# A change to a kernel

A Trainium2 kernel in raw Bass. Each change is traced through the code before it is run; then its result is given, and at the end why.

## The inputs

From the reference program:

~~~python
D_MODEL = 1024
BATCH = 1
SEQ = 256
DEPTH = 1
DEC_BATCH = 8
DEC_SEQ = 8
PAST_LEN = 2048
PAGE_SIZE = 128
D_CONF = D_MODEL
CONF_KERNEL = 31
D_SSM = D_MODEL
SSM_HEAD_DIM = 64
SSM_HEADS = D_SSM // SSM_HEAD_DIM
SSM_GROUPS = 2
SSM_HPG = SSM_HEADS // SSM_GROUPS
SSM_STATE = 128
SSM_CONV = 4
SSD_CHUNK = 128
XBC_DIM = D_SSM + 2 * SSM_GROUPS * SSM_STATE
D_MIX = D_CONF + D_SSM
IN_COLS = 2 * D_CONF + D_SSM + XBC_DIM + SSM_HEADS
MOE_GROUPS = 4
EXPERTS_PER_GROUP = 8
N_EXPERTS = MOE_GROUPS * EXPERTS_PER_GROUP
TOP_K_INNER = 2
D_EXPERT = D_MODEL // 2
EPS = 1e-6
kernel_name = 'hymba_conformer_ssd_hmoe_step'
~~~

The reference program's inputs, by name, type and shape:

~~~text
x_prompt: float32 [1, 256, 1024]
x_sample: float32 [8, 8, 1024]
state_conf_conv: float32 [1, 8, 30, 1024]
state_ssm_conv: float32 [1, 8, 3, 1536]
state_ssm: float32 [1, 8, 16, 64, 128]
ln_mix: float32 [1, 1024]
w_in: float32 [1, 1024, 4624]
conf_dw_w: float32 [1, 31, 1024]
conf_dw_b: float32 [1, 1024]
conf_ln_g: float32 [1, 1024]
conf_ln_b: float32 [1, 1024]
ssm_conv_w: float32 [1, 4, 1536]
ssm_conv_b: float32 [1, 1536]
ssm_dt_bias: float32 [1, 16]
ssm_a_log: float32 [1, 16]
ssm_d: float32 [1, 16]
ssm_norm_g: float32 [1, 1024]
w_out: float32 [1, 2048, 1024]
ln_ffn: float32 [1, 1024]
router_group_w: float32 [1, 1024, 4]
router_group_b: float32 [1, 4]
router_expert_w: float32 [1, 4, 1024, 8]
router_expert_b: float32 [1, 4, 8]
expert_w_gate: float32 [1, 32, 1024, 512]
expert_w_up: float32 [1, 32, 1024, 512]
expert_w_down: float32 [1, 32, 512, 1024]
ln_final: float32 [1024]
~~~

## The kernel

This version passes the check below. Parts that the changes do not touch are left out, as marked.

~~~python
from contextlib import ExitStack
import concourse.bass as bass
from concourse import mybir
ALU = mybir.AluOpType
ACT = mybir.ActivationFunctionType
AX = mybir.AxisListType
F32 = mybir.dt.float32
I32 = mybir.dt.int32
P = 128
D = 1024
KD = D // P
TP = 256
NB, TB = 8, 8
TS = NB * TB
T = TP + TS
TILES = [(0, 128), (128, 128), (256, 64)]
NC = D // P
KW = 31
HIST = KW - 1
SW = 4
SH = SW - 1
H, HD, NS, G = 16, 64, 128, 2
XBC = D + 2 * G * NS
XC_N = XBC // P
C_UA, C_UB, C_Z, C_X, C_DT = 0, D, 2 * D, 3 * D, 3 * D + XBC
SEQ_W = HIST + TB
U_W = HIST + TP + NB * SEQ_W
XSEQ_W = SH + TB
X_W = SH + TP + NB * XSEQ_W
EPS = 1e-6
NE, EG, NG = 32, 8, 4
# ... lines 32 to 37 stand in the diff
UNITS = ["ub0", "ua0", "ub1", "ua1", "x0", "x1", "x2", "z0", "z1", "o0", "o1", "o2", "o3"]
N_MIX = len(UNITS)
# ... lines 40 to 49 stand in the diff
        if c == 0:
            jobs += [(("dtT",), "act")]
        if c == 1:
            jobs += [(("ut", q), "act") for q in range(2)] + [(("us", q), "act") for q in range(2)]
    for c in range(NC):
        jobs += [(("in", "z", c), "act")]
        if c == 1:
            jobs += [(("xtail", q), "act") for q in range(3)] + [(("xs", q), "act") for q in range(3)]
    jobs += [(("mean",), "dve"), (("var",), "act")]
    for r in range(3):
        jobs += [(("xT", r, q), "dve") for q in range(2)] + [(("bT", r), "dve")]
        jobs += [(("acum", r), "dve"), (("cb", r), "dve")]
        jobs += [(("seg", r, q), "dve") for q in range(4)]
# ... lines 63 to 83 left out
JOBS = bank_jobs()
J = {name: n for n, (name, _) in enumerate(JOBS)}
# ... lines 86 to 89 left out
def build(nc, A, O):
    hn_dram = nc.dram_tensor("hn_scratch", (T, D), F32).ap()
    ye_dram = nc.dram_tensor("ye_scratch", (T * 4, D // 2), F32).ap()
    with ExitStack() as ctx:
# ... lines 94 to 96 left out
        def S(name):
            if name not in sems:
                sems[name] = ctx.enter_context(nc.semaphore("s_" + name))
            return sems[name]
        bank = [ctx.enter_context(nc.psum_tensor(f"bank{i}", [P, 512], F32)) for i in range(8)]
        ring = sb("ring", [P, R, UNIT])
        xt = sb("xt", [P, 3, D])
# ... lines 104 to 107 left out
        vv = sb("vv", [P, NC, T])
        xc = sb("xc", [P, XC_N, T])
# ... lines 110 to 112 left out
        ident = sb("ident", [P, P])
        tri = sb("tri", [P, P])
        later = sb("later", [P, P])
        before = sb("before", [P, P])
# ... lines 117 to 120 left out
        par = sb("par", [P, NC, N_PAR])
        spar = sb("spar", [P, XC_N, SW + 1])
        lnmix = sb("lnmix", [P, KD])
        lnffn = sb("lnffn", [P, KD])
        dtb = sb("dtb", [P, H])
        alog = sb("alog", [P, H])
        dsk = sb("dsk", [P, NC])
        xs = sb("xs", [P, XC_N, TS])
# ... lines 129 to 136 left out
        u_seq = u[:, :, HIST + TP:].rearrange("p c (b w) -> p c b w", b=NB)
        ht = ra[:, NC * U_W:].rearrange("p (k t) -> p k t", k=KD)
        xb = rb[:, :].rearrange("p (c t) -> p c t", c=XC_N)
        xb_seq = xb[:, :, SH + TP:].rearrange("p c (b w) -> p c b w", b=NB)
        pst, sst, sstate = yf[0:N_PAR, 0:D], zf[0:SW + 1, 0:XBC], vf[0:NB * SH, 0:XBC]
        cstate = [xcf[0:4 * HIST, D * h:D * h + D] for h in range(2)]
        sig = [yf[:, D + T * b:D + T * b + T] for b in range(2)]
        uac = [yf[:, D + 2 * T + T * b:D + 2 * T + T * b + T] for b in range(1)]
        usc = vv[:, :, TP:T]
        tmp = xtf[:, 0:XC_N * TS]
# ... lines 147 to 159 left out
        hp = ra[:, 3072:4096].rearrange("p (c n) -> p c n", c=NC)
        hpt = ra[:, 4096:5120].rearrange("p (c n) -> p c n", c=NC)
        h0t = [hp, hpt]
        h0 = [ra[:, 5120:6144], ra[:, 6144:7168], xtf[:, D:2 * D], xtf[:, 2 * D:3 * D]]
        h0 = [v.rearrange("p (b n) -> p b n", b=NB) for v in h0]
# ... lines 165 to 205 left out
        def bc(ap, shape):
            return ap.to_broadcast(shape)
        def wait(eng, sem, value):
            if isinstance(value, int) and value <= 0:
                return
            eng.wait_ge(sem, value)
        def wait_apart(eng, sem, value):
            eng.wait_ge(S("ident"), 1)
            eng.wait_ge(sem, value)
        filled = S("filled")
        free = {"act": S("act_read"), "dve": S("dve_read")}
        def take(pe, *name):
            n = J[name]
            if n >= 8:
                pe.wait_ge(free[JOBS[n - 8][1]], RANK[n - 8] + 1)
            return bank[n % 8]
        def got(eng, *name):
            eng.wait_ge(filled, J[name] + 1)
            return bank[J[name] % 8]
# ... lines 225 to 227 left out
        def after_read(eng, *name):
            eng.wait_ge(*read_of(name))
        ring_in = [S(f"ring_in{s}") for s in range(R)]
        def landed(eng, unit):
            n = UNITS.index(unit)
            eng.wait_ge(ring_in[n % R], 16 * (n // R + 1))
            return ring[:, n % R, :]
        slot_pre = [len([n for n in range(N_MIX) if n % R == s]) for s in range(R)]
        u_slot = [(N_MIX + m) % R for m in range(R)]
        ctx.enter_context(nc.allow_non_contiguous_dma(reason="small parameters and state rows"))
        block = ctx.enter_context(nc.Block())
        w_in = A["w_in"][0].rearrange("(p k) c -> p k c", k=KD)
        w_out = A["w_out"][0].rearrange("(c p) n -> p c n", p=P)
        def expert_src(m, e):
            w = [A["expert_w_gate"], A["expert_w_up"], A["expert_w_down"]][m % 3]
            v = w[0, bass.ds(e, 1)].rearrange("e a b -> (e a) b")
# ... lines 244 to 252 stand in the diff
            col = {"ub": C_UB, "ua": C_UA, "x": C_X, "z": C_Z}
            def slot_free(n):
                if n >= R:
                    old = UNITS[n - R]
                    if old == "o3":
                        sp_.wait_ge(filled, J[("outs",)] + 1)
                    elif old[0] == "o":
                        sp_.wait_ge(S("wo_used"), int(old[1]) + 1)
                    else:
                        sp_.wait_ge(filled, J[last[old]] + 1)
            for n, unit in enumerate(UNITS):
                slot_free(n)
                kind, i = unit[:-1], int(unit[-1])
                if kind == "o":
                    dst, src = ring[:, n % R, :].rearrange("p (c n) -> p c n", c=4), w_out[:, 4 * i:4 * i + 4, :]
                else:
# ... lines 269 to 277 stand in the diff
                    sp_.wait_ge(S("gu_done") if m % 3 < 2 else S("dn_done"), 2 * i + b - 1)
                    sp_.dma_start(ring[:, u_slot[m], :], expert_src(m, 2 * i + b)).then_inc(ring_in[u_slot[m]], 16)
            sp_.wait_ge(S("count_ready"), 1)
            over = sp_.value_load(mcount[0:1, 0:1], min_val=0, max_val=T)
            with sp_.If(over > CAP):
                sp_.wait_ge(S("dn_done"), NE)
                with sp_.Fori(0, MAXPASS - 1) as q:
                    with sp_.Fori(0, NE) as e:
                        sp_.wait_ge(S("sl_next"), q * NE + e + 1)
                        for m in range(3):
                            sp_.dma_start(ring[:, m, :], expert_src(m, e)).then_inc(S("sl_w"), 16)
            sp_.wait_ge(S("ye_all"), 1)
            sp_.wait_ge(S("dn_done"), NE)
            ye_tok = ye_dram.rearrange("(t c) n -> t (c n)", c=4)
            for r, (t0, n) in enumerate(TILES):
                sp_.dma_start(ring[0:n, r, 0:2 * D], ye_tok[t0:t0 + n, :]).then_inc(S("ye_in"), 16)
            for r, (t0, n) in enumerate(TILES):
                sp_.wait_ge(S("y_final"), r + 1)
# ... lines 296 to 301 stand in the diff
            def link(ins):
                own[0] += 1
                ins.then_inc(S("pool_own"), 1)
                pool.wait_ge(S("pool_own"), own[0])
# ... lines 306 to 308 left out
            for m in (ident, before, later):
# ... lines 310 to 312 left out
            pool.memset(u[:, :, 0:HIST], 0.0)
            link(pool.memset(xb[:, :, 0:SH], 0.0))
            sel = lambda o, pat, op, fill, base, cm: pool.affine_select(
                out=o, in_=o, compare_op=op, fill=fill, base=base, pattern=pat, channel_multiplier=cm)
            sel(ident[:, :], [[-1, P]], ALU.not_equal, 1.0, 0, 1).then_inc(S("ident"), 1)
# ... lines 318 to 322 left out
            for m in (trib, laterb):
                v = m[:, :].rearrange("p (b i) -> p b i", b=NB)
                link(sel(v, [[-TB, NB], [0, TB]], ALU.is_ge, 0.0, 0, 1))
                link(sel(v, [[TB, NB], [0, TB]], ALU.is_ge, 0.0, TB - 1, -1))
            for half in range(2):
                v = bmask[32 * half:32 * half + 32, :]
                link(sel(v, [[-TB, 4]], ALU.is_ge, 0.0, 0, 1))
                link(sel(v, [[TB, 4]], ALU.is_ge, 0.0, TB - 1, -1))
            pool.memset(dtk[:, :, :], 0.0).then_inc(S("consts"), 1)
            for c in range(NC):
                b = c % 2
                after_read(pool, "in", "a", c)
                pool.tensor_tensor(u[:, c, HIST:HIST + TP], uac[b][:, 0:TP], sig[b][:, 0:TP], ALU.mult)
                link(pool.tensor_tensor(usc[:, c, :], uac[b][:, TP:T], sig[b][:, TP:T], ALU.mult))
                pool.tensor_copy(u_seq[:, c, :, HIST:], usc[:, c, :].rearrange("p (b t) -> p b t", b=NB))\
# ... lines 338 to 400 stand in the diff
            for g in range(NG):
                pool.dma_start(wr[:, :, NG + EG * g:NG + EG * g + EG],
                               A["router_expert_w"][0, g].rearrange("(p k) n -> p k n", k=KD))\
                    .then_inc(S("wr_in"), 16)
            pool.dma_start(rbias[:, 0:NG], A["router_group_b"].to_broadcast([P, NG])).then_inc(S("wr_in"), 16)
# ... lines 406 to 411 stand in the diff
            pool.iota(desc8, [[-1, EG]], base=EG, channel_multiplier=0, allow_small_or_imprecise_dtypes=True)
            pool.iota(tokid, [[P, 3]], base=0, channel_multiplier=1, allow_small_or_imprecise_dtypes=True)
            link(pool.memset(halfrow, 2 * BIG))
            link(pool.memset(halfrow[CAP:P, :], 2 * BIG + 1))
# ... lines 416 to 421 left out
            def carry_wait(w):
                pool.tensor_tensor(wait_word[:, w:w + 1], halfrow, halfrow, ALU.add)
# ... lines 424 to 427 left out
            def scatter_dma(b, sem):
                pool.indirect_dma_start(ye_dram[:, :], bass.IndirectOffsetOnAxis(ap=scur[b][:, 0:1], axis=0),
                                        yo[b], None, bounds_check=4 * T - 1, oob_is_err=False)\
                    .then_inc(sem, 16)
# ... lines 432 to 455 left out
            with pool.If(over > CAP):
                pool.memset(gat[0], 0.0).then_inc(S("sl_next"), 1)
                with pool.Fori(0, MAXPASS - 1) as q:
                    pool.wait_ge(S("sl_idx"), q + 1)
                    carry_wait(2)
                    with pool.Fori(0, NE) as e:
# ... lines 462 to 469 left out
                        pool.wait_ge(S("sl_y"), n + 1)
                        carry_wait(4)
                        scatter_dma(0, S("sl_sc"))
                        pool.wait_ge(S("sl_sc"), 16 * (n + 1))
# ... lines 474 to 482 stand in the diff
            for r, (t0, n) in enumerate(TILES):
                pe.wait_ge(S("xn"), r + 1)
                for q in range(2):
# ... lines 486 to 510 stand in the diff
                pt = take(pe, *name)
                if unit is None:
                    w, m = wdt, H
                else:
                    w, m = landed(pe, unit).rearrange("p (k c) -> p k c", k=KD)[:, :, P * c:P * c + P], P
# ... lines 516 to 523 stand in the diff
            for c in range(XC_N):
                project(("in", "x", c), f"x{c // 4}", c % 4)
                if c == 0:
                    after_read(pe, "in", "dt", 0)
                    pt = take(pe, "dtT")
                    for r, (t0, n) in enumerate(TILES):
                        ins = pe.transpose(pt[0:n, H * r:H * r + H], dtr[:, t0:t0 + n], ident[0:H, 0:H])
                    ins.then_inc(filled, 1)
                if c == 1:
                    pe.wait_ge(S("glu"), NC)
                    for q in range(2):
                        pt = take(pe, "ut", q)
                        for k in range(4):
                            ins = pe.transpose(pt[0:HIST, P * k:P * k + P], u[:, 4 * q + k, TP:TP + HIST],
                                               ident[:, :])
                        ins.then_inc(filled, 1)
                    for q in range(2):
                        pt = take(pe, "us", q)
                        for k in range(4):
                            ins = pe.transpose(pt[0:TS, P * k:P * k + P], usc[:, 4 * q + k, :], ident[:, :])
                        ins.then_inc(filled, 1)
            for c in range(NC):
                project(("in", "z", c), f"z{c // 4}", c % 4)
                if c == 1:
                    after_read(pe, "in", "x", XC_N - 1)
                    for q in range(3):
                        pt = take(pe, "xtail", q)
                        for k in range(4):
                            ins = pe.transpose(pt[0:SH, P * k:P * k + P], xb[:, 4 * q + k, TP:TP + SH], ident[:, :])
                        ins.then_inc(filled, 1)
                    for q in range(3):
                        pt = take(pe, "xs", q)
                        for k in range(4):
                            ins = pe.transpose(pt[0:TS, P * k:P * k + P], xs[:, 4 * q + k, :], ident[:, :])
# ... lines 558 to 563 stand in the diff
            ins.then_inc(filled, 1)
            pe.wait_ge(S("vsq"), 1)
            pt = take(pe, "var")
            for c in range(NC):
                ins = pe.matmul(pt[:, 0:T], ones[:, :], yt[:, c, :], start=c == 0, stop=c == NC - 1)
            ins.then_inc(filled, 1)
            pe.wait_ge(S("xact"), 1)
            for r, (t0, n) in enumerate(TILES):
                m_tri, m_later = (tri, later) if r < 2 else (trib, laterb)
                tt = toks(r)
                for q in range(2):
                    pt = take(pe, "xT", r, q)
                    for k in range(4):
                        ins = pe.transpose(pt[0:n, P * k:P * k + P], xc[:, 4 * q + k, tt], ident[:, :])
# ... lines 578 to 642 left out
            pt = take(pe, "yds")
            for k in range(NC):
                for hh in range(2):
                    hd = 2 * k + hh
                    ins = pe.matmul(pt[64 * hh:64 * hh + 64, TS * k:TS * k + TS],
                                    xdt[0:TS, 2, HD * hd:HD * hd + HD], segs[:, hd, :], start=True, stop=True)
            ins.then_inc(filled, 1)
            pe.wait_ge(S("xw"), 3)
# ... lines 651 to 657 stand in the diff
                        ins = pe.transpose(pt[:, P * k:P * k + P], h0[c % 4][:, 4 * q + k, :], ident[:, :])
                    ins.then_inc(filled, 1)
                for q in range(2):
                    pt = take(pe, "sts", c, q)
# ... lines 662 to 665 left out
                after_read(pe, "h0T", c, 1)
                pt = take(pe, "yos", c)
                for b in range(NB):
                    ins = pe.matmul(pt[:, TB * b:TB * b + TB], h0t[c % 2][:, b, :],
                                    xc[:, NC + G + g, TP + TB * b:TP + TB * b + TB], start=True, stop=True)
# ... lines 671 to 729 left out
            slot_values(take(pe, "slots")).then_inc(filled, 1)
            after_read(pe, "slots")
            pe.wait_ge(free["act"], len([1 for _, who in JOBS if who == "act"]))
# ... lines 733 to 781 left out
            with pe.If(over > CAP):
                pe.wait_ge(S("xgt"), NE + 1)
                pe.wait_ge(S("yo"), NE)
                with pe.Fori(0, MAXPASS - 1) as q:
# ... lines 786 to 788 left out
                    with pe.Fori(0, NE) as e:
# ... lines 790 to 795 left out
                        gate_up(0, ring[:, 0, :], ring[:, 1, :]).then_inc(S("sl_gu"), 1)
                        wait_apart(pe, S("sl_hid"), n + 1)
                        hidden_T(0).then_inc(S("sl_hT"), 1)
                        pe.wait_ge(S("sl_hidt"), n + 1)
# ... lines 800 to 830 stand in the diff
            pt = got(act, "spar")
            act.activation(spar[:, :, :].rearrange("p c r -> p (c r)"), pt[:, 0:60], ACT.Copy)
            act.wait_ge(S("consts"), 1)
            for c in range(XC_N):
                ins = act.activation(xb_seq[:, c, :, 0:SH],
                                     pt[:, 60 + 24 * c:84 + 24 * c].rearrange("p (b t) -> p b t", b=NB), ACT.Copy)
            ins.then_inc(free["act"], 1)
            for h in range(2):
                for q in range(2):
                    pt = got(act, "cst", h, q)
                    for c in range(4):
                        ins = act.activation(u_seq[:, 4 * q + c, 4 * h:4 * h + 4, 0:HIST],
                                             pt[:, 120 * c:120 * c + 120].rearrange("p (b t) -> p b t", b=4), ACT.Copy)
                    ins.then_inc(free["act"], 1)
# ... lines 845 to 854 stand in the diff
            act.wait_ge(S("glu"), NC)
            act.activation(dtr, pt[0:H, 0:T], ACT.Copy).then_inc(free["act"], 1)
            def rows_out(dst, pt, q):
                act.activation(dst[:, 512 * q:512 * q + 512], pt[0:dst.shape[0], :], ACT.Copy)\
                    .then_inc(free["act"], 1)
            for c in range(XC_N):
                pt = got(act, "in", "x", c)
                act.activation(xb[:, c, SH:SH + TP], pt[:, 0:TP], ACT.Copy)
                act.activation(xs[:, c, :], pt[:, TP:T], ACT.Copy).then_inc(free["act"], 1)
                if c == 0:
                    pt = got(act, "dtT")
                    for r in range(3):
                        n = TILES[r][1]
                        ins = act.activation(dtk[0:n, r, :], pt[0:n, H * r:H * r + H], ACT.Copy)
                    ins.then_inc(free["act"], 1)
                if c == 1:
# ... lines 871 to 875 left out
                    act.dma_start(O["new_conf_conv_prompt"][0, 0], ut_rows).then_inc(S("u_out"), 16)
                    for b in range(NB):
                        act.dma_start(O["new_conf_conv_sample"][0, b, HIST - TB:HIST, :],
                                      us_rows[TB * b:TB * b + TB, :]).then_inc(S("u_out"), 16)
            for c in range(NC):
                pt = got(act, "in", "z", c)
                act.activation(zz[:, c, :], pt[:, 0:T], ACT.Silu).then_inc(free["act"], 1)
                if c == 1:
# ... lines 884 to 888 left out
                    act.dma_start(O["new_ssm_conv_prompt"][0, 0], xtail_rows).then_inc(S("x_out"), 16)
                    for t in range(SH):
                        act.dma_start(O["new_ssm_conv_sample"][0, :, t, :], xs_rows[TB - SH + t:TS:TB, :])\
                            .then_inc(S("x_out"), 16)
            act.wait_ge(S("xconv"), XC_N)
            act.wait_ge(S("xconv_s"), 1)
# ... lines 895 to 902 left out
            act.wait_ge(S("x_out"), 16 * (1 + SH))
            act.activation(yt[:, :, :], vv[:, :, :], ACT.Square).then_inc(S("vsq"), 1)
            pt = got(act, "var")
            act.activation(yt[:, 0, :], pt[:, 0:T], ACT.Sqrt, scale=1.0 / D, bias=ssq[:, 7:8]).then_inc(free["act"], 1)
# ... lines 907 to 911 left out
            for r, (t0, n) in enumerate(TILES):
# ... lines 913 to 915 left out
                act.activation(dte[0:n, :], na[0:n, H:2 * H], ACT.Exp, scale=-1.0).then_inc(S("dte"), 1)
# ... lines 917 to 921 left out
                if r == 1:
                    for q in range(2):
                        pt = got(act, "eb", r, q)
                        act.activation(eb[:, 4 * q:4 * q + 4, :], pt[:, :].rearrange("p (c i) -> p c i", c=4), ACT.Exp)\
                            .then_inc(free["act"], 1)
                    for q in range(2):
                        pt = got(act, "hpT", q)
                        act.activation(hpt[:, 4 * q:4 * q + 4, :], pt[:, :].rearrange("p (c i) -> p c i", c=4),
                                       ACT.Copy).then_inc(free["act"], 1)
                if r == 2:
                    act.wait_ge(S("hp_done"), 1)
                    pt = got(act, "eb", r, 0)
                    act.activation(ebs, pt[:, :].rearrange("p (c i) -> p c i", c=NC), ACT.Exp)\
                        .then_inc(free["act"], 1)
            act.wait_ge(S("hp_out"), 16)
            for c in range(NC):
                if c >= 2:
                    act.wait_ge(filled, J[("yos", c - 2)] + 1)
                for q in range(2):
                    pt = got(act, "h0T", c, q)
                    act.activation(h0t[c % 2][:, 4 * q:4 * q + 4, :], pt[:, :].rearrange("p (b n) -> p b n", b=4),
                                   ACT.Copy).then_inc(free["act"], 1)
            act.wait_ge(S("gated"), 1)
            act.activation(sq, yt[:, :, :], ACT.Square).then_inc(S("ysq"), 1)
            for g, name in enumerate(("rms", "rms1")):
                pt = got(act, name)
                act.activation(rs[:, g, :], pt[:, 0:T], ACT.Sqrt, scale=1.0 / (D // G), bias=ssq[:, 7:8])\
                    .then_inc(free["act"], 1)
# ... lines 950 to 957 left out
            act.dma_start(gfin, A["ln_final"].rearrange("(a d) -> a d", a=1).to_broadcast([P, D])).then_inc(S("gfin_in"), 16)
            for r, (t0, n) in enumerate(TILES):
                act.wait_ge(S("hn"), r + 1)
                act.dma_start(hn_dram[t0:t0 + n, :], hn[0:n, r, :]).then_inc(S("hn_out"), 16)
# ... lines 962 to 990 left out
            act.wait_ge(S("keep_out"), 16)
            act.wait_ge(S("u_out"), 16 * (1 + NB))
        @block.vector
        def _(dve):
            own = [0]
            def link(ins):
                own[0] += 1
                ins.then_inc(S("dve_own"), 1)
                dve.wait_ge(S("dve_own"), own[0])
            tt_ = lambda out, a, b, op: dve.tensor_tensor(out, a, b, op)
            stt = lambda out, a, s_, b, op0, op1: dve.scalar_tensor_tensor(out=out, in0=a, scalar=s_, in1=b,
                                                                           op0=op0, op1=op1)
            dve.wait_ge(S("rt"), 1)
            link(dve.reciprocal(rst[:, 3:6], rst[:, 0:3]))
# ... lines 1005 to 1011 stand in the diff
                    v = pt[:, :].rearrange("p (k t) -> p k t", k=4)[:, :, 0:n]
                    tt_(ht[:, 4 * q:4 * q + 4, toks(r)], v,
                        bc(lnmix[:, 4 * q:4 * q + 4].unsqueeze(2), [P, 4, n]), ALU.mult).then_inc(free["dve"], 1)
            def conv(src, dst, w, bias_row, taps, chunks, ready, sem, step):
                n = 0
                for c0 in range(0, chunks, 2):
                    ready(c0 + 1)
                    for k in range(taps):
                        for c in (c0, c0 + 1):
                            v, o = src[:, c, k:k + TP], dst[:, c, 0:TP]
                            if k == 0:
                                ins = dve.tensor_scalar(o, v, w[:, c, 0:1], w[:, c, bias_row:bias_row + 1],
                                                        ALU.mult, ALU.add)
                            else:
                                dve.wait_ge(step, n if k == taps - 1 and c > c0 else n - 1)
                                ins = stt(o, v, w[:, c, k:k + 1], o, ALU.mult, ALU.add)
                            if k < taps - 1:
                                ins.then_inc(step, 1)
                                n += 1
                            else:
                                ins.then_inc(sem, 1)
            after_read(dve, "par")
            conv(u, vv, par, R_DWB, KW, NC, lambda c: dve.wait_ge(S("glu"), c + 1), S("conv"), S("tap"))
            after_read(dve, "dtT")
            dve.wait_ge(S("ssm_in"), 16 * 5)
            dve.wait_ge(S("consts"), 1)
            link(tt_(dtk[:, :, :], dtk[:, :, :], bc(dtb[:, :].unsqueeze(1), [P, 3, H]), ALU.add))
            d48 = dtk[:, :, :].rearrange("p r h -> p (r h)")
# ... lines 1040 to 1045 stand in the diff
            link(tt_(sp[:, 1, :], sp[:, 1, :], sp[:, 2, :], ALU.mult))
            link(tt_(sp[:, 2, :], sp[:, 1, :], sp[:, 1, :], ALU.mult))
            link(dve.tensor_scalar(sp[:, 3, :], sp[:, 2, :], 1.0 / 17, None, ALU.mult))
            for k in (15, 13, 11, 9, 7, 5, 3):
                link(stt(sp[:, 3, :], sp[:, 3, :], 1.0 / k, sp[:, 2, :], ALU.add, ALU.mult))
            link(stt(sp[:, 3, :], sp[:, 3, :], 1.0, sp[:, 1, :], ALU.add, ALU.mult))
            link(dve.tensor_scalar(sp[:, 4, :], d48, 0.0, None, ALU.max))
            link(stt(d48, sp[:, 3, :], 2.0, sp[:, 4, :], ALU.mult, ALU.add))
            stt(dta[:, :, :], dtk[:, :, :], -1.0, bc(alog[:, :].unsqueeze(1), [P, 3, H]), ALU.mult, ALU.mult)\
                .then_inc(S("dta"), 1)
            pt = got(dve, "mean")
            stt(vv[:, :, :], bc(pt[:, 0:T].unsqueeze(1), [P, NC, T]), -1.0 / D, vv[:, :, :], ALU.mult, ALU.add)\
                .then_inc(free["dve"], 1)
            after_read(dve, "mean")
            dve.sem_inc(S("v_mean"), 1)
            after_read(dve, "var")
            link(dve.reciprocal(yt[:, 0, :], yt[:, 0, :]))
            tt_(vv[:, :, :], vv[:, :, :], bc(yt[:, 0:1, :], [P, NC, T]), ALU.mult).then_inc(S("v_norm"), 1)
            dve.wait_ge(S("v_norm"), 1)
            dve.wait_ge(S("x_out"), 16 * (1 + SH))
            for r, (t0, n) in enumerate(TILES):
                sg, m_tri = (seg, tri) if r < 2 else (segs, trib)
                for q in range(2):
                    pt = got(dve, "xT", r, q)
                    tt_(xdt[0:n, r, 512 * q:512 * q + 512].rearrange("p (h c) -> p h c", h=8),
                        pt[0:n, :].rearrange("p (h c) -> p h c", h=8),
                        bc(dtk[0:n, r, 8 * q:8 * q + 8].unsqueeze(2), [n, 8, HD]), ALU.mult).then_inc(free["dve"], 1)
                pt = got(dve, "bT", r)
                dve.tensor_copy(bt[0:n, r, :], pt[0:n, 0:G * NS]).then_inc(free["dve"], 1)
                pt = got(dve, "acum", r)
                dve.tensor_scalar(na[0:n, :], pt[0:n, 0:2 * H], -1.0, None, ALU.mult).then_inc(free["dve"], 1)
                pt = got(dve, "cb", r)
                tt_(cbm[0:n, :, 0:n], pt[0:n, 0:2 * P].rearrange("p (g i) -> p g i", g=G)[:, :, 0:n],
                    bc(m_tri[0:n, 0:n].unsqueeze(1), [n, G, n]), ALU.mult).then_inc(free["dve"], 1)
                after_read(dve, "cb", r)
                for q in range(4):
# ... lines 1082 to 1086 left out
                    ins.then_inc(free["dve"], 1)
                dve.wait_ge(S("dte"), r + 1)
                if r > 0:
                    dve.wait_ge(filled, J[("st", r - 1, 1)] + 1)
                tt_(xw[0:n, :].rearrange("p (h c) -> p h c", h=H), xdt[0:n, r, :].rearrange("p (h c) -> p h c", h=H),
                    bc(dte[0:n, :].unsqueeze(2), [n, H, HD]), ALU.mult).then_inc(S("xw"), 1)
# ... lines 1093 to 1098 left out
                if r == 1:
                    after_read(dve, "eb", 1, 1)
                    for q in range(2):
                        pt = got(dve, "yo", q)
                        tt_(yt[:, 4 * q:4 * q + 4, toks(r)], c4(pt), eb[:, 4 * q:4 * q + 4, :], ALU.mult)\
                            .then_inc(free["dve"], 1)
                    after_read(dve, "yo", 1)
                if r < 2:
                    for q in range(2):
# ... lines 1108 to 1110 left out
                        ins.then_inc(free["dve"], 1)
                    for q in range(2):
# ... lines 1113 to 1120 left out
                        ins.then_inc(free["dve"], 1)
                    if r == 1:
                        after_read(dve, "st", 1, 1)
                        dve.sem_inc(S("hp_done"), 1)
            dve.wait_ge(filled, J[("yd", 1, 1)] + 1)
# ... lines 1126 to 1128 left out
            dve.tensor_copy(yt[:, :, TP:T], pt[:, :].rearrange("p (c i) -> p c i", c=NC)).then_inc(free["dve"], 1)
            after_read(dve, "yds")
            after_read(dve, "eb", 2, 0)
            for c in range(NC):
                for q in range(2):
# ... lines 1134 to 1139 left out
                    ins.then_inc(free["dve"], 1)
                after_read(dve, "sts", c, 1)
                dve.sem_inc(S("h0_new"), 1)
# ... lines 1143 to 1145 left out
                tt_(ebs[:, c, :], ebs[:, c, :], pt[:, 0:TS], ALU.mult).then_inc(free["dve"], 1)
# ... lines 1147 to 1160 left out
            dve.wait_ge(S("x_again"), 48)
            for r in range(2):
                for q in range(2):
                    pt = got(dve, "out", r, q)
                    v = xt[:, r, 512 * q:512 * q + 512]
                    tt_(v, v, pt[:, :], ALU.add).then_inc(free["dve"], 1)
                after_read(dve, "out", r, 1)
                dve.sem_inc(S("x2"), 1)
# ... lines 1169 to 1172 left out
            ins.then_inc(free["dve"], 1)
            after_read(dve, "outs")
            dve.sem_inc(S("x2"), 1)
# ... lines 1176 to 1180 left out
            for r, (t0, n) in enumerate(TILES):
                for q in range(2):
                    pt = got(dve, "h2", r, q)
                    v = pt[:, :].rearrange("p (k t) -> p k t", k=4)[:, :, 0:n]
                    tt_(h2t[:, 4 * q:4 * q + 4, toks(r)], v,
                        bc(lnffn[:, 4 * q:4 * q + 4].unsqueeze(2), [P, 4, n]), ALU.mult).then_inc(free["dve"], 1)
# ... lines 1187 to 1190 left out
            tt_(lg[0:TS, 2, :], pt[0:TS, 72:108], rbias[0:TS, :], ALU.add).then_inc(free["dve"], 1)
# ... lines 1192 to 1229 left out
            tt_(aa, e1, e2, ALU.add).then_inc(S("chosen"), 1)
            pt = got(dve, "rank")
            dve.tensor_copy(pos, pt[:, 0:3 * NE].rearrange("p (r n) -> p r n", r=3))
            dve.tensor_copy(cnt, pt[:, 3 * NE:4 * NE]).then_inc(free["dve"], 1)
# ... lines 1234 to 1256 left out
            slot_indices(got(dve, "slots")).then_inc(free["dve"], 1)
            after_read(dve, "slots")
            dve.sem_inc(S("idx"), 1)
# ... lines 1260 to 1304 left out
            for r, (t0, n) in enumerate(TILES):
                link(tt_(xt[0:n, r, :], xt[0:n, r, :], ring[0:n, r, 0:D], ALU.add))
                tt_(xt[0:n, r, :], xt[0:n, r, :], ring[0:n, r, D:2 * D], ALU.add).then_inc(S("x3"), 1)
# ... lines 1308 to 1326 left out
    arrays, ins, outs = {}, {}, {}
# ... lines 1328 to 1330 left out
        ins[name] = nc.dram_tensor(f"in_{name}", a.shape, mybir.dt.from_np(a.dtype), kind="ExternalInput").ap()
# ... lines 1332 to 1336 left out
~~~

## The check

Each version is built for the chip and then run in the instruction-level simulator with its race detector on. The run must end, and the outputs must be finite and agree with the reference within bounds. A version can fail by a data race, a semaphore race, a deadlock, NaN or inf, wrong values, a read of memory that it has not written, or a refusal by the build. The simulator fills memory that was never written with NaN and refuses most reads of bytes that still belong to an earlier tile.

## Change 1, to the kernel above

~~~diff
--- before.py
+++ after.py
@@ -32,6 +32,7 @@
 FE = 512
 CAP = 64
 MAXPASS = T // CAP
+NC_POOL = 5
 BIG = 8192.0
 R = 6
 UNIT = 4096
@@ -40,10 +41,12 @@
 R_DWB, R_LNG, R_LNB, R_NG, N_PAR = KW, KW + 1, KW + 2, KW + 3, KW + 4
 def bank_jobs():
     jobs = [(("xt", r, q), "dve") for r in range(3) for q in range(2)]
-    jobs += [(("par",), "act"), (("spar",), "act")]
-    jobs += [(("cst", h, q), "act") for h in range(2) for q in range(2)]
     for c in range(NC):
-        jobs += [(("in", "b", c), "act"), (("in", "a", c), "act")]
+        jobs += [(("in", "b", c), "act")]
+        if c == 0:
+            jobs += [(("par",), "act"), (("spar",), "act")]
+            jobs += [(("cst", h, q), "act") for h in range(2) for q in range(2)]
+        jobs += [(("in", "a", c), "act")]
     jobs += [(("in", "dt", 0), "act")]
     for c in range(XC_N):
         jobs += [(("in", "x", c), "act")]
@@ -244,9 +247,13 @@
             return v.rearrange("(p k) f -> p (k f)", p=P)
         @block.sync
         def _(sp_):
-            for r, (t0, n) in enumerate(TILES):
+            def load_x(r, sem):
+                t0, n = TILES[r]
                 src = A["x_prompt"][0, t0:t0 + n, :] if r < 2 else A["x_sample"].rearrange("b t d -> (b t) d")
-                sp_.dma_start(xt[0:n, r, :], src).then_inc(S("x_in"), 16)
+                sp_.dma_start(xt[0:n, r, :], src).then_inc(sem, 16)
+            for r in range(3):
+                load_x(r, S(f"x_in{r}"))
+            sp_.dma_start(lnmix[:, :], A["ln_mix"].rearrange("a (p k) -> (a p) k", k=KD)).then_inc(S("mix_in"), 16)
             last = {"ub0": ("in", "a", 3), "ua0": ("in", "a", 3), "ub1": ("in", "a", 7), "ua1": ("in", "a", 7),
                     "x0": ("in", "x", 3), "x1": ("in", "x", 7), "x2": ("in", "x", 11),
                     "z0": ("in", "z", 3), "z1": ("in", "z", 7)}
@@ -269,9 +276,50 @@
                     c0 = col[kind] + 512 * i
                     dst, src = ring[:, n % R, :].rearrange("p (k c) -> p k c", k=KD), w_in[:, :, c0:c0 + 512]
                 sp_.dma_start(dst, src).then_inc(ring_in[n % R], 16)
-            for m in range(R):
+                if n == 1:
+                    ld = lambda dst, src: sp_.dma_start(dst, src).then_inc(S("par_in"), 16)
+                    ld(pst[0:KW, :], A["conf_dw_w"][0])
+                    for row, name in ((R_DWB, "conf_dw_b"), (R_LNG, "conf_ln_g"), (R_LNB, "conf_ln_b"),
+                                      (R_NG, "ssm_norm_g")):
+                        ld(pst[row:row + 1, :], A[name])
+                    ld(sst[0:SW, :], A["ssm_conv_w"][0])
+                    ld(sst[SW:SW + 1, :], A["ssm_conv_b"])
+                    ld(sstate, A["state_ssm_conv"][0].rearrange("b t c -> (b t) c"))
+                    for h in range(2):
+                        ld(cstate[h], A["state_conf_conv"][0, 4 * h:4 * h + 4].rearrange("b t c -> (b t) c"))
+            def first_expert_unit(m):
                 slot_free(N_MIX + m)
                 sp_.dma_start(ring[:, u_slot[m], :], expert_src(m, m // 3)).then_inc(ring_in[u_slot[m]], 16)
+            pair = lambda t, c: t[0, :, 2 * c:2 * c + 2].rearrange("b h p n -> (h p) b n")
+            def h0_load(c):
+                sp_.dma_start(h0[c % 4], pair(A["state_ssm"], c)).then_inc(S(f"h0_in{c % 4}"), 16)
+            sp_.wait_ge(S("conv"), NC)
+            sp_.wait_ge(S("conv_s"), 1)
+            sp_.wait_ge(S("conv_s2"), 1)
+            sp_.wait_ge(filled, J[("in", "z", NC - 1)] + 1)
+            for c in range(2):
+                h0_load(c)
+            sp_.wait_ge(S("x_out"), 16 * (1 + SH))
+            for c in range(2, 4):
+                h0_load(c)
+            first_expert_unit(0)
+            first_expert_unit(1)
+            sp_.wait_ge(S("hp_done"), 1)
+            sp_.dma_start(O["new_ssm_prompt"][0, 0].rearrange("(c h) p n -> (h p) c n", c=NC), hp)\
+                .then_inc(S("hp_out"), 16)
+            for c in range(NC):
+                sp_.wait_ge(S("h0_new"), c + 1)
+                sp_.dma_start(pair(O["new_ssm_sample"], c), h0[c % 4]).then_inc(S(f"h0_out{c % 4}"), 16)
+                if c + 4 < NC:
+                    sp_.wait_ge(S(f"h0_out{c % 4}"), 16)
+                    h0_load(c + 4)
+            for k in range(2, 4):
+                sp_.wait_ge(S(f"h0_out{k}"), 32)
+            sp_.wait_ge(filled, J[("sts", NC - 1, 1)] + 1)
+            for r in range(3):
+                load_x(r, S("x_again"))
+            for m in range(2, R):
+                first_expert_unit(m)
             with sp_.Fori(1, NE // 2) as i:
                 for m in range(R):
                     b = m // 3
@@ -296,6 +344,9 @@
                 dst = O["y_prompt"][0, t0:t0 + n, :] if r < 2 else O["y_sample"].rearrange("b t d -> (b t) d")
                 sp_.dma_start(dst, xt[0:n, r, :]).then_inc(S("y_out"), 16)
             sp_.wait_ge(S("y_out"), 48)
+            sp_.wait_ge(S("hp_out"), 16)
+            for k in range(4):
+                sp_.wait_ge(S(f"h0_out{k}"), 32)
         @block.gpsimd
         def _(pool):
             own = [0]
@@ -338,63 +389,20 @@
                     .then_inc(S("glu"), 1)
             pool.wait_ge(S("glu"), NC)
             pool.wait_ge(*read_of(("cst", 1, 1)))
-            w4 = lambda w, k, n: bc(w[:, :, k:k + 1].unsqueeze(3), [P, n, NB, TB])
-            acc = vv[:, :, TP:T].rearrange("p c (b t) -> p c b t", b=NB)
-            tmp4 = tmp[:, 0:NC * TS].rearrange("p (c b t) -> p c b t", c=NC, b=NB)
+            w4 = lambda w, k, n: bc(w[:, 0:n, k:k + 1].unsqueeze(3), [P, n, NB, TB])
+            acc = vv[:, 0:NC_POOL, TP:T].rearrange("p c (b t) -> p c b t", b=NB)
+            tmp4 = tmp[:, 0:NC_POOL * TS].rearrange("p (c b t) -> p c b t", c=NC_POOL, b=NB)
             pool.wait_ge(filled, J[("us", 1)] + 1)
-            link(pool.tensor_tensor(acc, u_seq[:, :, :, 0:TB], w4(par, 0, NC), ALU.mult))
-            link(pool.tensor_tensor(acc, acc, w4(par, R_DWB, NC), ALU.add))
+            link(pool.tensor_tensor(acc, u_seq[:, 0:NC_POOL, :, 0:TB], w4(par, 0, NC_POOL), ALU.mult))
+            link(pool.tensor_tensor(acc, acc, w4(par, R_DWB, NC_POOL), ALU.add))
             for k in range(1, KW):
-                link(pool.tensor_tensor(tmp4, u_seq[:, :, :, k:k + TB], w4(par, k, NC), ALU.mult))
+                link(pool.tensor_tensor(tmp4, u_seq[:, 0:NC_POOL, :, k:k + TB], w4(par, k, NC_POOL), ALU.mult))
                 ins = pool.tensor_tensor(acc, acc, tmp4, ALU.add)
                 if k < KW - 1:
                     link(ins)
                 else:
                     ins.then_inc(S("conv_s"), 1)
             pool.wait_ge(S("conv_s"), 1)
-            after_read(pool, "in", "x", XC_N - 1)
-            link(pool.tensor_copy(xb_seq[:, :, :, SH:], xs[:, :, :].rearrange("p c (b t) -> p c b t", b=NB)))
-            acc = xc[:, :, TP:T].rearrange("p c (b t) -> p c b t", b=NB)
-            tmp4 = tmp.rearrange("p (c b t) -> p c b t", c=XC_N, b=NB)
-            pool.wait_ge(S("u_out"), 16 * (1 + NB))
-            link(pool.tensor_tensor(acc, xb_seq[:, :, :, 0:TB], w4(spar, 0, XC_N), ALU.mult))
-            link(pool.tensor_tensor(acc, acc, w4(spar, SW, XC_N), ALU.add))
-            for k in range(1, SW):
-                link(pool.tensor_tensor(tmp4, xb_seq[:, :, :, k:k + TB], w4(spar, k, XC_N), ALU.mult))
-                ins = pool.tensor_tensor(acc, acc, tmp4, ALU.add)
-                if k < SW - 1:
-                    link(ins)
-                else:
-                    ins.then_inc(S("xconv_s"), 1)
-            pool.wait_ge(S("xconv_s"), 1)
-            def h0_load(c):
-                for b in range(NB):
-                    pool.dma_start(h0[c % 4][:, b, :], A["state_ssm"][0, b, 2 * c:2 * c + 2].rearrange(
-                        "h p n -> (h p) n")).then_inc(S(f"h0_in{c % 4}"), 16)
-            pool.wait_ge(S("conv"), NC)
-            pool.wait_ge(filled, J[("in", "z", NC - 1)] + 1)
-            for c in range(2):
-                h0_load(c)
-            pool.wait_ge(S("x_out"), 16 * (1 + SH))
-            for c in range(2, 4):
-                h0_load(c)
-            pool.wait_ge(S("hp_done"), 1)
-            pool.dma_start(O["new_ssm_prompt"][0, 0].rearrange("(c h) p n -> (h p) c n", c=NC), hp)\
-                .then_inc(S("hp_out"), 16)
-            for c in range(NC):
-                pool.wait_ge(S("h0_new"), c + 1)
-                for b in range(NB):
-                    pool.dma_start(O["new_ssm_sample"][0, b, 2 * c:2 * c + 2].rearrange("h p n -> (h p) n"),
-                                   h0[c % 4][:, b, :]).then_inc(S(f"h0_out{c % 4}"), 16)
-                if c + 4 < NC:
-                    pool.wait_ge(S(f"h0_out{c % 4}"), 16 * NB)
-                    h0_load(c + 4)
-            for k in range(2, 4):
-                pool.wait_ge(S(f"h0_out{k}"), 2 * 16 * NB)
-            pool.wait_ge(filled, J[("sts", NC - 1, 1)] + 1)
-            for r, (t0, n) in enumerate(TILES):
-                src = A["x_prompt"][0, t0:t0 + n, :] if r < 2 else A["x_sample"].rearrange("b t d -> (b t) d")
-                pool.dma_start(xt[0:n, r, :], src).then_inc(S("x_again"), 16)
             pool.wait_ge(S("gated"), 1)
             pool.dma_start(wr[:, :, 0:NG], A["router_group_w"][0].rearrange("(p k) n -> p k n", k=KD))\
                 .then_inc(S("wr_in"), 16)
@@ -406,6 +414,8 @@
             pool.dma_start(rbias[:, NG:], A["router_expert_b"].rearrange("a g e -> a (g e)").to_broadcast([P, NE]))\
                 .then_inc(S("wr_in"), 16)
             pool.wait_ge(S("y_done"), 1)
+            for k in range(2):
+                pool.wait_ge(S(f"h0_out{k}"), 32)
             pool.iota(slotno[:, :].rearrange("p (a s) -> p a s", a=2), [[0, 2], [1, CAP]], base=0,
                       channel_multiplier=0, allow_small_or_imprecise_dtypes=True)
             pool.iota(desc4, [[-1, NG]], base=NG, channel_multiplier=0, allow_small_or_imprecise_dtypes=True)
@@ -474,9 +484,6 @@
                         carry_wait(5)
                         pool.memset(gcur[1], 0).then_inc(S("sl_next"), 1)
             pool.memset(gat[0], 0.0).then_inc(S("ye_all"), 1)
-            pool.wait_ge(S("hp_out"), 16)
-            for k in range(4):
-                pool.wait_ge(S(f"h0_out{k}"), 2 * 16 * NB)
         @block.tensor
         def _(pe):
             pe.wait_ge(S("ident"), 1)
@@ -486,25 +493,6 @@
                     pt = take(pe, "xt", r, q)
                     for k in range(4):
                         ins = pe.transpose(pt[:, P * k:P * k + n], xt[0:n, r, 4 * q + k:D:KD], ident[0:n, 0:n])
-                    ins.then_inc(filled, 1)
-            pe.wait_ge(S("par_in"), 16 * 11)
-            pt = take(pe, "par")
-            for c in range(NC):
-                ins = pe.transpose(pt[:, N_PAR * c:N_PAR * (c + 1)], pst[:, P * c:P * c + P],
-                                   ident[0:N_PAR, 0:N_PAR])
-            ins.then_inc(filled, 1)
-            pt = take(pe, "spar")
-            for c in range(XC_N):
-                pe.transpose(pt[:, 5 * c:5 * c + 5], sst[:, P * c:P * c + P], ident[0:5, 0:5])
-                ins = pe.transpose(pt[:, 60 + 24 * c:84 + 24 * c], sstate[:, P * c:P * c + P], ident[0:24, 0:24])
-            ins.then_inc(filled, 1)
-            for h in range(2):
-                for q in range(2):
-                    pt = take(pe, "cst", h, q)
-                    for c in range(4):
-                        cc = 4 * q + c
-                        ins = pe.transpose(pt[:, 120 * c:120 * c + 120], cstate[h][:, P * cc:P * cc + P],
-                                           ident[0:120, 0:120])
                     ins.then_inc(filled, 1)
             pe.wait_ge(*read_of(("xt", 2, 1)))
             def project(name, unit, c):
@@ -516,8 +504,30 @@
                 for k in range(KD):
                     ins = pe.matmul(pt[0:m, 0:T], w[:, k, :], ht[:, k, :], start=k == 0, stop=k == KD - 1)
                 ins.then_inc(filled, 1)
+            def parameters_T():
+                pe.wait_ge(S("par_in"), 16 * 10)
+                pt = take(pe, "par")
+                for c in range(NC):
+                    ins = pe.transpose(pt[:, N_PAR * c:N_PAR * (c + 1)], pst[:, P * c:P * c + P],
+                                       ident[0:N_PAR, 0:N_PAR])
+                ins.then_inc(filled, 1)
+                pt = take(pe, "spar")
+                for c in range(XC_N):
+                    pe.transpose(pt[:, 5 * c:5 * c + 5], sst[:, P * c:P * c + P], ident[0:5, 0:5])
+                    ins = pe.transpose(pt[:, 60 + 24 * c:84 + 24 * c], sstate[:, P * c:P * c + P], ident[0:24, 0:24])
+                ins.then_inc(filled, 1)
+                for h in range(2):
+                    for q in range(2):
+                        pt = take(pe, "cst", h, q)
+                        for c in range(4):
+                            cc = 4 * q + c
+                            ins = pe.transpose(pt[:, 120 * c:120 * c + 120], cstate[h][:, P * cc:P * cc + P],
+                                               ident[0:120, 0:120])
+                        ins.then_inc(filled, 1)
             for c in range(NC):
                 project(("in", "b", c), f"ub{c // 4}", c % 4)
+                if c == 0:
+                    parameters_T()
                 project(("in", "a", c), f"ua{c // 4}", c % 4)
             pe.wait_ge(S("wdt_in"), 16)
             project(("in", "dt", 0), None, 0)
@@ -558,6 +568,7 @@
                         ins.then_inc(filled, 1)
             pe.wait_ge(S("conv"), NC)
             pe.wait_ge(S("conv_s"), 1)
+            pe.wait_ge(S("conv_s2"), 1)
             pt = take(pe, "mean")
             for c in range(NC):
                 ins = pe.matmul(pt[:, 0:T], ones[:, :], vv[:, c, :], start=c == 0, stop=c == NC - 1)
@@ -651,7 +662,7 @@
             pe.wait_ge(S("bm"), 1)
             for c in range(NC):
                 g = c // 4
-                pe.wait_ge(S(f"h0_in{c % 4}"), 16 * NB * (c // 4 + 1))
+                pe.wait_ge(S(f"h0_in{c % 4}"), 16 * (c // 4 + 1))
                 for q in range(2):
                     pt = take(pe, "h0T", c, q)
                     for k in range(4):
@@ -800,31 +811,24 @@
                         down(0, ring[:, 2, :]).then_inc(S("sl_dn"), 1)
         @block.scalar
         def _(act):
-            ld = lambda dst, src, sem="par_in": act.dma_start(dst, src).then_inc(S(sem), 16)
-            ld(pst[0:KW, :], A["conf_dw_w"][0])
-            for row, name in ((R_DWB, "conf_dw_b"), (R_LNG, "conf_ln_g"), (R_LNB, "conf_ln_b"), (R_NG, "ssm_norm_g")):
-                ld(pst[row:row + 1, :], A[name])
-            ld(sst[0:SW, :], A["ssm_conv_w"][0])
-            ld(sst[SW:SW + 1, :], A["ssm_conv_b"])
-            ld(sstate, A["state_ssm_conv"][0].rearrange("b t c -> (b t) c"))
-            for h in range(2):
-                ld(cstate[h], A["state_conf_conv"][0, 4 * h:4 * h + 4].rearrange("b t c -> (b t) c"))
-            ld(lnmix[:, :], A["ln_mix"].rearrange("a (p k) -> (a p) k", k=KD))
-            row = lambda name, n: A[name][0:1, :].to_broadcast([P, n])
-            ld(dtb[:, :], row("ssm_dt_bias", H), "ssm_in")
-            ld(alog[:, :], row("ssm_a_log", H), "ssm_in")
-            for hh in range(2):
-                ld(dsk[64 * hh:64 * hh + 64, :], A["ssm_d"][0:1, hh:H:2].to_broadcast([HD, NC]), "ssm_in")
-            ld(lnffn[:, :], A["ln_ffn"].rearrange("a (p k) -> (a p) k", k=KD), "ssm_in")
-            act.dma_start(O["new_conf_conv_sample"][0, :, 0:HIST - TB, :], A["state_conf_conv"][0, :, TB:HIST, :])\
-                .then_inc(S("keep_out"), 16)
-            act.wait_ge(S("x_in"), 48)
             act.wait_ge(S("eps"), 1)
             for r, (t0, n) in enumerate(TILES):
+                act.wait_ge(S(f"x_in{r}"), 16)
                 act.activation(yf[0:n, D:2 * D], xt[0:n, r, :], ACT.Square, accum_out=ssq[0:n, r:r + 1])\
                     .then_inc(S("sq"), 1)
                 act.wait_ge(S("sq"), r + 1)
             act.activation(rst[:, 0:3], ssq[:, 0:3], ACT.Sqrt, scale=1.0 / D, bias=ssq[:, 7:8]).then_inc(S("rt"), 1)
+            ld = lambda dst, src: act.dma_start(dst, src).then_inc(S("ssm_in"), 16)
+            row = lambda name, n: A[name][0:1, :].to_broadcast([P, n])
+            ld(dtb[:, :], row("ssm_dt_bias", H))
+            ld(alog[:, :], row("ssm_a_log", H))
+            for hh in range(2):
+                ld(dsk[64 * hh:64 * hh + 64, :], A["ssm_d"][0:1, hh:H:2].to_broadcast([HD, NC]))
+            ld(lnffn[:, :], A["ln_ffn"].rearrange("a (p k) -> (a p) k", k=KD))
+            act.dma_start(O["new_conf_conv_sample"][0, :, 0:HIST - TB, :], A["state_conf_conv"][0, :, TB:HIST, :])\
+                .then_inc(S("keep_out"), 16)
+            pt = got(act, "in", "b", 0)
+            act.activation(sig[0], pt[:, 0:T], ACT.Sigmoid).then_inc(free["act"], 1)
             pt = got(act, "par")
             act.activation(par[:, :, :].rearrange("p c r -> p (c r)"), pt[:, 0:NC * N_PAR], ACT.Copy)\
                 .then_inc(free["act"], 1)
@@ -845,10 +849,11 @@
             act.dma_start(wdt, w_in[:, :, C_DT:C_DT + H]).then_inc(S("wdt_in"), 16)
             for c in range(NC):
                 b = c % 2
-                pt = got(act, "in", "b", c)
-                if c >= 2:
-                    act.wait_ge(S("glu"), c - 1)
-                act.activation(sig[b], pt[:, 0:T], ACT.Sigmoid).then_inc(free["act"], 1)
+                if c > 0:
+                    pt = got(act, "in", "b", c)
+                    if c >= 2:
+                        act.wait_ge(S("glu"), c - 1)
+                    act.activation(sig[b], pt[:, 0:T], ACT.Sigmoid).then_inc(free["act"], 1)
                 pt = got(act, "in", "a", c)
                 act.activation(uac[b], pt[:, 0:T], ACT.Copy).then_inc(free["act"], 1)
             pt = got(act, "in", "dt", 0)
@@ -1005,7 +1010,7 @@
             for r, (t0, n) in enumerate(TILES):
                 dve.tensor_scalar(xt[0:n, r, :], xt[0:n, r, :], rst[0:n, 3 + r:4 + r], None, ALU.mult)\
                     .then_inc(S("xn"), 1)
-            dve.wait_ge(S("par_in"), 16 * 11)
+            dve.wait_ge(S("mix_in"), 16)
             for r, (t0, n) in enumerate(TILES):
                 for q in range(2):
                     pt = got(dve, "xt", r, q)
@@ -1040,6 +1045,27 @@
             stt(sp[:, 0, :], d48, -1.0, d48, ALU.mult, ALU.max).then_inc(S("dt_abs"), 1)
             dve.wait_ge(S("u_out"), 16 * (1 + NB))
             conv(xb, xc, spar, SW, SW, XC_N, lambda c: after_read(dve, "in", "x", c), S("xconv"), S("xtap"))
+            link(dve.tensor_copy(xb_seq[:, :, :, SH:], xs[:, :, :].rearrange("p c (b t) -> p c b t", b=NB)))
+            seqs = lambda t, c: t[:, c, TP:T].rearrange("p (b t) -> p b t", b=NB)
+            def conv_seqs(src, dst, w, bias_row, taps, chunks, sem, step):
+                n = 0
+                for k in range(taps):
+                    for c in chunks:
+                        v, o = src[:, c, :, k:k + TB], seqs(dst, c)
+                        if k == 0:
+                            ins = dve.tensor_scalar(o, v, w[:, c, 0:1], w[:, c, bias_row:bias_row + 1],
+                                                    ALU.mult, ALU.add)
+                        else:
+                            dve.wait_ge(step, n - len(chunks) + 1)
+                            ins = stt(o, v, w[:, c, k:k + 1], o, ALU.mult, ALU.add)
+                        ins.then_inc(step, 1)
+                        n += 1
+                dve.wait_ge(step, n)
+                dve.sem_inc(sem, 1)
+            dve.wait_ge(filled, J[("us", 1)] + 1)
+            after_read(dve, "cst", 1, 1)
+            conv_seqs(u_seq, vv, par, R_DWB, KW, range(NC_POOL, NC), S("conv_s2"), S("stap"))
+            conv_seqs(xb_seq, xc, spar, SW, SW, range(XC_N), S("xconv_s"), S("xstap"))
             dve.wait_ge(S("dt_exp"), 1)
             link(dve.tensor_scalar(sp[:, 2, :], sp[:, 1, :], 2.0, None, ALU.add))
             link(dve.reciprocal(sp[:, 2, :], sp[:, 2, :]))
~~~

### Trace

1. The hunks in order.
- `NC_POOL = 5`; `bank_jobs` moves par, spar and four cst jobs behind `("in","b",0)`.
- Sync: x loads on `x_in0..2`, lnmix on `mix_in`, ten parameter loads after unit 1, h0 loads and stores, `hp_out`, `x_again`; expert units split 2 + 4; tail waits.
- Pool: sample convolution cut to chunks 0-4; xconv_s block and h0 traffic removed; waits on `h0_out0/1` added before the iotas.
- PE: parameter transposes move into `parameters_T`; `conv_s2` wait; `h0_in` count 16.
- ACT: loads leave, a per-tile `x_in` wait, sigmoid 0 ahead of par.
- DVE: `mix_in`; a copy into `xb_seq`; `conv_seqs` for u chunks 5-7 and all 12 xb chunks.

2. Bank numbering. xt is 0-5, in-b0 6, par 7, spar 8, cst 9-12, in-a0 13, in-b1 14. PE takes in that order: project b, `parameters_T`, project a. ACT reads b0, par, spar, cst, a0; its loop skips b for c=0 through `if c > 0`. spar (bank 0) waits for dve rank 0, cst for ranks 1-4, a0 (bank 5) for rank 5, and b1 (bank 6) for the ACT read of b0. Every one of those reads comes earlier in its reader's stream. The lines that fill `RANK` are left out; that name is not edited.

3. Parameter count: dw_w 1, four rows, conv_w, conv_b, sstate, two cstate = 10, against `16 * 10`. lnmix left that semaphore, and its reader waits for `mix_in` 16. Could sync stall before issuing them? Units 0 and 1 have n < R, so `slot_free` does nothing. Unit 6 waits for in-a3, after those loads are issued. No cycle.

4. Do parameter staging buffers get overwritten sooner? pst is `yf[..., 0:D]`; the Square output and sig[0] lie at D and above. sstate lies in vf rows 0-23 and is read by the spar transposes. DVE's first write to vv waits for glu >= 2, which follows the ACT read of in-a0, after spar on ACT's FIFO. cstate lies in xcf, which ACT and DVE write only after the cst transposes. sig[0] overlaps Square's output, both on ACT, with `sq` waited between. Closed.

5. ACT's start: each Square waits for its own `x_in{r}` 16, one DMA per semaphore, so no other increment can stand in. ssm_in is dtb, alog, two dsk and lnffn = 5, equal to `16 * 5` on DVE.

6. DVE sample convolution of u. Chunks are 5, 6, 7. For k=0, n runs 0-2. At k=1, c=5, n=3: wait 1, so the write of chunk 5 is complete. n=4 waits 2, n=5 waits 3. In the middle, k=15, c=5, n=45 waits 43; instruction 42 is the previous one on chunk 5. Last is n=92, wait 91; then `wait_ge(step, 93)` precedes `sem_inc`. The Trainium skill says a same-engine read-after-write needs a wait; it is there.
With 12 chunks: n=12 waits 1, n=47 waits 36, final wait 48. Each accumulator is complete before its next read.

7. Inputs of that convolution. u_seq history is ACT's work in cst, closed by `after_read(dve, "cst", 1, 1)`. Its new samples come from pool under `glu`, and DVE waited for glu 8 in `conv`. The destination vv[:, 5:8, TP:T] is also usc. Its readers are pool's copy (glu) and PE's transposes, closed by `J[("us", 1)] + 1`. Pool's convolution writes only chunks 0-4, so the two engines' accumulators do not meet. par was waited for.

8. xb: the copy reads xs, written by ACT before its in-x increment; `conv` ended on in-x 11. The copy is linked, so it is complete before the k=0 reads. xb_seq's first three columns are written before ACT's in-x reads. The destination xc had a u_out guard on pool; DVE has `wait_ge(S("u_out"), 16 * (1 + NB))` before both xb convolutions. The earlier prompt convolution touches columns below SH+TP = 259, so the copy does not disturb it. Operands are SBUF float32, with at most three free dimensions in the copy, and a [P,1] scalar and two free dimensions in the convolution: legal for VectorE.

9. Is there a cycle? ACT waits for `xconv_s` after z7 and, by the DVE order, supplies `dt_exp` later (those ACT lines are left out). DVE issues both `conv_seqs` before waiting for `dt_exp`. It needs us,1 and in-x 11, which PE fills before z; their ACT reads also precede the `xconv_s` wait. PE waits for `conv_s2` only before mean. The DVE mean read comes later. No cycle.

10. h0 addresses. U_W is 30+256+304 = 590, so u ends at 4720 and ht covers 4720-7280. h0[0] and h0[1] at 5120-7168 lie inside ht. Its last reader is z7's matmul, waited for by sync. h0[2] and h0[3] are xtf 1024-3072; sync waits for x_out. Pool formerly waited for u_out too. Is that lost? Sync waits for `conv_s2`, raised by DVE after its own u_out wait, so u_out is implied. Pool's tmp is now xtf 0-320 and ends with `conv_s`, also waited for.

11. h0 counts: one DMA per pair. PE wants 16 for c<4, 32 for c>=4. Sync at c=0 stores, waits for h0_out0 = 16, loads c=4. At c=4 it stores with no reload; the total is 32. The view `b h p n -> (h p) b n` merges h stride 8192 over p stride 128 with 64 rows, so dim 0 is one step of 128; the SBUF side has partitions in dim 0. Both sides move 1024 elements per partition. The reload follows `h0_new` and the completed store.

12. x_again overwrites xtf. Sync waits for h0_out2/3 = 32, the last sts, and earlier x_out and conv_s. h0_out0/1 concern ra; pool waits for both at 32 before the iotas. What else rewrites ra 5120-7168 depends on omitted aliases; DVE's later work still waits for `x_again`. The base leaves the same point in omitted lines, so this is an open question, not a finding.

13. hp spans ra 3072-4096, over u chunks 5 and 6. Their new reader is DVE, which waited for its steps before writing hp; pool now reads only up to 2950, and mean follows conv_s. Closed.

14. Expert units. m=0 is n=13, old z0; m=1 is n=14, old z1: both are filled by z7. m=2..4 wait for wo_used 1..3 and m=5 for outs. `x_again` is issued before them, so DVE's additions can proceed, and PE reaches outs without those additions. Sync's hp_done and h0_new waits need no later sync DMA: the h0 loads and the hp store are already issued. Pool's later `gated` wait gives the router loads their order after yos; where wr lies is omitted.

15. Weighing: every printed count, bank and alias closes. The riskiest new access is the h0[2]/h0[3] load from sync into xtf, behind `sp_.wait_ge(S("x_out"), 16 * (1 + SH))`. What remains is a possible race in ra through omitted aliases. The forecast is that the version passes.

Verdict before the run: it passes the check (chance of passing: 80 in 100).

### Result

The version passed the check.

## Why change 1 passed

A near version read memory that it had not written, or went out of bounds:

~~~text
RuntimeError: Attempt to read data for psum tensor bank5 (id: 6) accessed memory that's partially uninitialized
~~~

From that version to this one (the hunks that bear on the fault; 4 others are left out):

~~~diff
--- before.py
+++ after.py
@@ -502,26 +505,28 @@
                     ins = pe.matmul(pt[0:m, 0:T], w[:, k, :], ht[:, k, :], start=k == 0, stop=k == KD - 1)
                 ins.then_inc(filled, 1)
+            def parameters_T():
+                pe.wait_ge(S("par_in"), 16 * 10)
+                pt = take(pe, "par")
+                for c in range(NC):
+                    ins = pe.transpose(pt[:, N_PAR * c:N_PAR * (c + 1)], pst[:, P * c:P * c + P],
+                                       ident[0:N_PAR, 0:N_PAR])
+                ins.then_inc(filled, 1)
+                pt = take(pe, "spar")
+                for c in range(XC_N):
+                    pe.transpose(pt[:, 5 * c:5 * c + 5], sst[:, P * c:P * c + P], ident[0:5, 0:5])
+                    ins = pe.transpose(pt[:, 60 + 24 * c:84 + 24 * c], sstate[:, P * c:P * c + P], ident[0:24, 0:24])
+                ins.then_inc(filled, 1)
+                for h in range(2):
+                    for q in range(2):
+                        pt = take(pe, "cst", h, q)
+                        for c in range(4):
+                            cc = 4 * q + c
+                            ins = pe.transpose(pt[:, 120 * c:120 * c + 120], cstate[h][:, P * cc:P * cc + P],
+                                               ident[0:120, 0:120])
+                        ins.then_inc(filled, 1)
             for c in range(NC):
                 project(("in", "b", c), f"ub{c // 4}", c % 4)
                 if c == 0:
-                    pe.wait_ge(S("par_in"), 16 * 10)
-                    pt = take(pe, "par")
-                    for c in range(NC):
-                        ins = pe.transpose(pt[:, N_PAR * c:N_PAR * (c + 1)], pst[:, P * c:P * c + P],
-                                           ident[0:N_PAR, 0:N_PAR])
-                    ins.then_inc(filled, 1)
-                    pt = take(pe, "spar")
-                    for c in range(XC_N):
-                        pe.transpose(pt[:, 5 * c:5 * c + 5], sst[:, P * c:P * c + P], ident[0:5, 0:5])
-                        ins = pe.transpose(pt[:, 60 + 24 * c:84 + 24 * c], sstate[:, P * c:P * c + P], ident[0:24, 0:24])
-                    ins.then_inc(filled, 1)
-                    for h in range(2):
-                        for q in range(2):
-                            pt = take(pe, "cst", h, q)
-                            for c in range(4):
-                                cc = 4 * q + c
-                                ins = pe.transpose(pt[:, 120 * c:120 * c + 120], cstate[h][:, P * cc:P * cc + P],
-                                                   ident[0:120, 0:120])
-                            ins.then_inc(filled, 1)
+                    parameters_T()
                 project(("in", "a", c), f"ua{c // 4}", c % 4)
             pe.wait_ge(S("wdt_in"), 16)
~~~

The easiest place to break is the order of PE's first projections. `bank_jobs` puts `("in","b",0)` at job 6, par and spar at 7 and 8, the four cst jobs at 9 to 12, and `("in","a",0)` at 13, which is bank 5. After the transposes PE must still hold `c = 0`. `def parameters_T():` ensures that: its inner `for c in range(...)` loops bind a local name, so `project(("in", "a", c), ...)` keeps the outer value.

The near version had those loops inline. The last one, `for c in range(4)`, left `c = 3`. PE then projected `("in","a",3)`, job 19, into bank 3 and raised `filled` to 14. That satisfies ACT's `got(act, "in", "a", 0)`, which reads `pt[:, 0:T]` of bank 5. Only `("xt",2,1)`, job 5, had written bank 5: 64 columns at each of 0, 128, 256 and 384. Columns 64 to 127 and 192 to 255 of the 320 read had no data, which matches the message's "bank5" and "partially uninitialized". The deciding rule is Python's scoping, seen in the code, with the message supplying the bank.

On a chip. No chip run of this version is shown, and a pass in the simulator leaves that open.

The trace in hindsight. The outcome was right, but no step decided the riskiest point. Step 2 says "PE takes in that order: project b, `parameters_T`, project a" and checks bank order, never the value of `c` after the call. Step 6 is false at "Last is n=92, wait 91": 92 - 3 + 1 = 90. Instruction 89 is the previous one on chunk 7, so 90 suffices. The pass shows no race through the omitted aliases of `ra` that step 12 left open in this run. Step 2 rested on the left-out `RANK`; steps 9, 12 and 14 rested partly on left-out ACT lines, aliases and the place of `wr`.

To carry over. When a block with its own loops is moved into the body of an outer Python loop, check whether its loop names overwrite the outer index used afterwards, and follow that index to the bank and `filled` count it selects.
